# A change to a kernel

A Trainium2 kernel in raw Bass. Each change is traced through the code before it is run; then its result is given, and at the end why.

## The inputs

From the reference program:

~~~python
D_MODEL = 1024
BATCH = 1
SEQ = 256
DEPTH = 2
CTX_LEN = 256
GRID_W = 64
D_MIX = D_MODEL
DIFF_HEADS = 4
DIFF_HEAD_DIM = 32
DIFF_V_DIM = 2 * DIFF_HEAD_DIM
DIFF_WIDTH = DIFF_HEADS * DIFF_V_DIM
HGRN_HEADS = 4
HGRN_K = 128
HGRN_V = 128
HGRN_WIDTH = HGRN_HEADS * HGRN_V
HGRN_CHUNK = 32
SWA_Q_HEADS = 4
SWA_KV_HEADS = 2
SWA_GROUP = SWA_Q_HEADS // SWA_KV_HEADS
SWA_HEAD_DIM = 64
SWA_WIDTH = SWA_Q_HEADS * SWA_HEAD_DIM
WINDOW = 128
Q_BLOCK = 128
D_FF = 2816
N_EXPERTS = 8
TOP_K = 2
ROPE_BASE = 10000.0
NORM_EPS = 1e-6
IN_SIZES = (DIFF_WIDTH,) * 3 + (HGRN_WIDTH,) * 5 + (SWA_WIDTH, SWA_KV_HEADS * SWA_HEAD_DIM, SWA_KV_HEADS * SWA_HEAD_DIM)
D_IN = sum(IN_SIZES)
N_DENSE = (DEPTH + 1) // 2
N_MOE = DEPTH // 2
F32 = jnp.float32
kernel_name = 'hymba_style_diffusion_hybrid_trunk'
_drawn_inputs = setup_inputs
def setup_inputs(seed: int = 0) -> dict:
    key = jax.random.key(seed)
    ks = jax.random.split(key, 24)
    nrm = lambda k, shape, s: jax.random.normal(k, shape, F32) * s
    gain = lambda k, shape: 1.0 + 0.02 * jax.random.normal(k, shape, F32)
    return {
        'x': nrm(ks[0], (BATCH, SEQ, D_MODEL), 1.0),
        'c': nrm(ks[1], (BATCH, D_MODEL), 1.0),
        'ctx': nrm(ks[2], (BATCH, CTX_LEN, D_MODEL), 1.0),
        'c_ctx': nrm(ks[3], (D_MODEL,), 1.0),
        'ada_w': nrm(ks[4], (DEPTH, D_MODEL, 6 * D_MODEL), 0.5 * D_MODEL ** -0.5),
        'ada_b': nrm(ks[5], (DEPTH, 6 * D_MODEL), 0.02),
        'norm_mix_g': gain(ks[6], (DEPTH, D_MODEL)),
        'norm_ffn_g': gain(ks[7], (DEPTH, D_MODEL)),
        'w_in': nrm(ks[8], (DEPTH, D_MODEL, D_IN), D_MODEL ** -0.5),
        'w_out': nrm(ks[9], (DEPTH, D_MIX, D_MODEL), D_MIX ** -0.5),
        'diff_qk_norm_g': gain(ks[10], (DEPTH, 2, DIFF_HEAD_DIM)),
        'diff_lambda': nrm(ks[11], (DEPTH, 4, DIFF_HEAD_DIM), 0.1),
        'diff_subln_g': gain(ks[12], (DEPTH, DIFF_V_DIM)),
        'hgrn_lb_logits': nrm(ks[13], (2, DEPTH, HGRN_WIDTH), 0.5),
        'hgrn_norm_g': gain(ks[14], (DEPTH, HGRN_V)),
        'swa_qk_norm_g': gain(ks[15], (DEPTH, 2, SWA_HEAD_DIM)),
        'swa_sink': nrm(ks[16], (DEPTH, SWA_Q_HEADS), 0.5),
        'ffn_w1': nrm(ks[17], (N_DENSE, D_MODEL, D_FF), D_MODEL ** -0.5),
        'ffn_w3': nrm(ks[18], (N_DENSE, D_MODEL, D_FF), D_MODEL ** -0.5),
        'ffn_w2': nrm(ks[19], (N_DENSE, D_FF, D_MODEL), D_FF ** -0.5),
        'moe_router': nrm(ks[20], (N_MOE, D_MODEL, N_EXPERTS), D_MODEL ** -0.5),
        'moe_w1': nrm(ks[21], (N_MOE, N_EXPERTS, D_MODEL, D_FF), D_MODEL ** -0.5),
        'moe_w3': nrm(ks[22], (N_MOE, N_EXPERTS, D_MODEL, D_FF), D_MODEL ** -0.5),
        'moe_w2': nrm(ks[23], (N_MOE, N_EXPERTS, D_FF, D_MODEL), D_FF ** -0.5),
    }
def setup_inputs(seed=0):
    import zlib
    import numpy as np
    out = dict(_drawn_inputs(seed))
    spreads = {}
    factors = {'norm_mix_g': 6.389,
     'norm_ffn_g': 3.872,
     'diff_qk_norm_g': 8.0,
     'diff_lambda': 2.712,
     'diff_subln_g': 50.52,
     'hgrn_lb_logits': 8.0,
     'hgrn_norm_g': 6.904,
     'swa_qk_norm_g': 8.0,
     'swa_sink': 8.0}
    for name, (base, spread) in spreads.items():
        noise = np.random.default_rng([zlib.crc32(name.encode()), seed]).standard_normal(out[name].shape)
        drawn = base * np.exp(spread * noise) if base else spread * noise
        out[name] = jnp.asarray(drawn.astype(out[name].dtype))
    for name, factor in factors.items():
        out[name] = (out[name] * factor).astype(out[name].dtype)
    return out
~~~

## The kernel

This version passes the check below. Parts that the changes do not touch are left out, as marked.

~~~python
from contextlib import ExitStack
import math
import numpy as np
import concourse.bass as bass
import concourse.mybir as mybir
F32 = mybir.dt.float32
U8 = mybir.dt.uint8
BF16 = mybir.dt.bfloat16
I32 = mybir.dt.int32
ALU = mybir.AluOpType
ACT = mybir.ActivationFunctionType
AX = mybir.AxisListType
P = 128
D = 1024
KC = D // P
NT = 4
CTX_TILES, LAT_TILES = (0, 1), (2, 3)
DEPTH = 2
D_IN = 3840
D_FF = 2816
FC = D_FF // P
# ... lines 22 to 24 left out
WINDOW = 128
NH = 4
# ... lines 27 to 35 stand in the diff
    k = np.zeros((P, K_ALL), np.float32)
    def put(name, a):
        a = np.asarray(a, np.float32)
        k[:a.shape[0], K_AT[name]:K_AT[name] + a.shape[1]] = a
# ... lines 40 to 46 left out
    for dim, kc, ks in ((32, K_C32, K_S32), (64, K_C64, K_S64)):
# ... lines 48 to 50 left out
        for half, pos in enumerate((row, col)):
# ... lines 52 to 57 left out
        put(ks, s.reshape(2, P, dim).transpose(1, 0, 2).reshape(P, 2 * dim))
    swa = np.zeros((P, 2, P), np.float32)
    for b in range(2):
# ... lines 61 to 71 stand in the diff
    for n, m in enumerate(LEVELS):
        same = s // (2 * m) == t // (2 * m)
# ... lines 74 to 76 left out
def bc(ap, axis, n):
    ap = ap.unsqueeze(axis)
    shape = list(ap.shape)
    shape[axis] = n
    return ap.to_broadcast(shape)
def trunk(nc, t):
    ctx = ExitStack()
    with ctx:
        def sb(name, shape, dt=F32):
            return ctx.enter_context(nc.sbuf_tensor(name, shape, dt))
        sems = {}
        def S(name):
            if name not in sems:
                sems[name] = ctx.enter_context(nc.semaphore(name))
            return sems[name]
        X = sb("X", [P, NT, D])
        GATE = sb("GATE", [P, 2, 2, D])
        K = sb("K", [P, K_ALL])
# ... lines 95 to 101 stand in the diff
        QKG = sb("QKG", [P, DEPTH, 2, 32])
        SUBG = sb("SUBG", [P, DEPTH, 64])
        HNG = sb("HNG", [P, DEPTH, 128])
        SQKG = sb("SQKG", [P, DEPTH, 2, 64])
        SINK = sb("SINK", [P, DEPTH, NH])
        NSINK = sb("NSINK", [P, DEPTH, NH])
        LBL = sb("LBL", [P, 2, DEPTH, NH])
        LBT = sb("LBT", [P, 6, 2, NH])
# ... lines 110 to 116 stand in the diff
        def kc(name, w=None):
            return K[:, K_AT[name]:K_AT[name] + (w or K_WIDTH[name])]
        ident = kc(K_ID)
        def A(at, *shape):
            n = int(np.prod(shape))
            a = int(at * 256)
            v = ARENA[:, a:a + n]
            names = "abcde"[:len(shape)]
            if len(shape) == 1:
                return v
            return v.rearrange(f"p ({' '.join(names)}) -> p {' '.join(names)}", **dict(zip(names[1:], shape[1:])))
        ST = [A(0, NH, 512), A(8, NH, 512)]
# ... lines 129 to 135 left out
        V = A(72, NT, 512)
        G = A(80, NT, 512)
        AQK = A(88, NT, 512)
        AV = A(96, NT, 256)
        CQKV = A(100, NT, 512)
# ... lines 141 to 147 left out
        EX = A(24, 4, 2, 512)
        AT = A(40, 2, 512)
# ... lines 150 to 160 stand in the diff
            return v[:, 0], v[:, 1]
        ACTH, ACTL = parts(16, 44, FC, 512)
        HTH, HTL = parts(113, 16, KC, 512)
        MTH, MTL = parts(0, 16, KC, 512)
        WSPLIT = [parts(61 + 16 * i, 16, KC, 512) for i in range(2)]
        HSPLIT = [parts(145 + 8 * i, 8, KC // 2, 512) for i in range(2)]
# ... lines 167 to 173 stand in the diff
            "s_kt": 6, "s_kd": 6, "s_kv": 6, "s_st": 6 * NH, "s_o": NT, "t_tp": 7,
            "a_msk": 2 * 2 * NH, "o_gated": 2 * NT,
# ... lines 176 to 179 left out
        for step in ("s", "mx", "nb", "exp", "r", "ratio", "p", "pt", "at", "pv", "o"):
# ... lines 181 to 190 stand in the diff
        def rows_of(v):
            return v.rearrange("p k n -> p (k n)").rearrange("p (c n) -> p c n", n=D)
        def item(key, place, pieces, used, split=False, part=lambda v: v):
# ... lines 194 to 200 stand in the diff
                free[b] = used
            if split:
                kind = "H" if place[0] == "H" else "W"
                users = slot_users[kind]
                hi, lo = (HSPLIT if kind == "H" else WSPLIT)[len(users) % 2]
                it["number"] = len(slot_users["H"]) + len(slot_users["W"]) + 1
                it["hi"], it["lo"] = part(hi), part(lo)
                it["slot_free"] = users[-2] if len(users) >= 2 else None
                for b in BLOCKS[place]:
                    free[b] = ("split_lo", it["number"])
                if kind == "H":
                    free[2 + len(users) % 2] = used
                users.append(used)
        def cols(w, a, n):
            return w.rearrange("(k p) n -> p k n", p=P)[:, :, a:a + n]
        def proj_units(L):
            out = []
            lat = LAT_TILES if L == DEPTH - 1 else range(NT)
            for key, kind, c0, w, eng in (
# ... lines 220 to 222 left out
                    ("bg", "N", C_BG, 512, "act"), ("av", "N", C_AV, 256, "dve")):
# ... lines 224 to 231 stand in the diff
        FFN_ITEMS += [("w2", n) for n in range(6)]
        SPLIT_ITEMS = [key for key in FFN_ITEMS if key[0] != "ada"]
        FFN_LOADS = [SPLIT_ITEMS[0], ("ada", 1, 0), SPLIT_ITEMS[1]]
        for j in range(1, 12):
            FFN_LOADS += [SPLIT_ITEMS[j + 1], ("ada", 1, j)]
# ... lines 237 to 244 stand in the diff
                last = max(i for i, u in enumerate(units) if u[0] == key)
                if key == "c":
                    pieces = [(slice(64 * n, 64 * n + 64), cols(t["w_in"][L], C_C + 64 * h, 64))
                              for n, h in enumerate((0, 2, 1, 3))]
                    pieces.append((slice(256, 512), cols(t["w_in"][L], C_C + 256, 256)))
# ... lines 250 to 255 stand in the diff
                    item(("out", L, h, half), f"H{half}",
                         [(slice(0, 512), cols(t["w_out"][L], 512 * h, 512)[:, 4 * half:4 * half + 4, :])],
                         ("out_half", 2 * L + h + 1) if half == 0 else ("out_mm", since(L, "out_mm") + n_out * (h + 1)),
                         split=True)
            if L == 0:
                for key in FFN_LOADS:
                    n = key[-1]
                    place = {"w1": "R0", "w3": "R0", "ada": "R1", "w2": f"R{n % 2}"}[key[0]]
                    if key[0] == "ada":
                        ada_item(1, n, place)
                    elif key[0] == "w2":
                        rows = min(4 * P, D_FF - 4 * P * n)
                        src = t["ffn_w2"][0][4 * P * n:4 * P * n + rows, :].rearrange("(c p) n -> p c n", p=P)
                        item(key, place, [(None, src)], ("ffn_y_mm", n + 1), split=True,
                             part=lambda v, r=rows // P: v[:, 0:2 * r, :])
# ... lines 271 to 275 left out
        def raw_full(eng, key):
            it = items[key]
            eng.wait_ge(S(f"ring_full_{it['place']}"), it["full"])
            return it["raw"]
        def act_split(act, key):
# ... lines 281 to 283 left out
            act.activation(it["hi"], raw, ACT.Copy).then_inc(S("split_hi"), 1)
# ... lines 285 to 292 left out
        def gate(L, which, r):
            return GATE[:, which, r, :] if L == 0 else GATE[:, 0, 1 - which, :]
        ENG = ("pe", "act", "dve", "pool")
        stage_count = {e: 0 for e in ENG}
        def stage_end(eng, me):
            eng.drain().then_inc(S(f"{me}_stage_done"), 1)
            stage_count[me] += 1
            for other in ENG:
                if other != me:
                    eng.wait_ge(S(f"{other}_stage_done"), stage_count[me])
        def rng(L):
            return (0, 1) if L < DEPTH - 1 else (1,)
# ... lines 305 to 381 stand in the diff
                act.wait_ge(S(n + "tp"), KC * v + k + 1)
                for r in sorted({x // 2 for x in tt}):
                    act.activation(HT[:, k, 256 * r:256 * r + 256], B(k % 4)[:, 256 * r:256 * r + 256], ACT.Identity,
                                   bias=MT[:, L, 3 * which, k, r:r + 1],
                                   scale=MT[:, L, 3 * which + 1, k, r:r + 1]).then_inc(S(n + "ht_act"), 1)
        def pool_norm(pool, L, which):
# ... lines 388 to 393 stand in the diff
        def dve_norm(dve, L, which):
            n, tt, v = "norm_", norm_tiles(L, which), 2 * L + which
# ... lines 396 to 401 stand in the diff
                dve.wait_ge(S(n + "tp"), KC * v + k + 1)
                for r in sorted({x // 2 for x in tt}):
                    dve.tensor_scalar(HT[:, k, 256 * r:256 * r + 256], B(k % 4)[:, 256 * r:256 * r + 256],
                                      MT[:, L, 3 * which + 1, k, r:r + 1], MT[:, L, 3 * which, k, r:r + 1],
                                      ALU.mult, ALU.add).then_inc(S(n + "ht_dve"), 1)
        def pe_norm(pe, L, which):
            n, tt, v = "norm_", norm_tiles(L, which), 2 * L + which
# ... lines 409 to 414 stand in the diff
                    mm = pe.transpose(B(k % 4)[:, P * x:P * x + P], XN[:, x, P * k:P * k + P], ident)
                mm.then_inc(S(n + "tp"), 1)
        def proj_places(L):
            seen = {"act": 0, "dve": 0}
# ... lines 419 to 433 stand in the diff
                    else:
                        mm = pe.matmul(B(bank)[:, 0:w], HT[:, k, P * u:P * u + P], slot[:, k, 0:w],
                                       start=k == 0, stop=k == KC - 1)
# ... lines 437 to 442 stand in the diff
                if key == "bq":
                    act.activation(Q[:, u, :], B(bank), ACT.Silu).then_inc(S("proj_act"), 1)
                elif key == "bg":
                    act.activation(G[:, u, :], B(bank), ACT.Silu).then_inc(S("proj_act"), 1)
                else:
                    d = 0 if key == "bff" else 1
                    act.activation(FG[d][:, u, :], B(bank), ACT.Sigmoid)
                    act.activation(KE[d][:, u, :], B(bank), ACT.Sigmoid, scale=-1.0).then_inc(S("proj_act"), 1)
        def dve_proj(dve, L, keys):
            dst = {"aqk": AQK, "c": CQKV, "bi": V, "av": AV}
# ... lines 453 to 458 stand in the diff
            n = "qk_"
# ... lines 460 to 465 left out
            dve.tensor_reduce(STAT[:, 0, 0:64], TMP.rearrange("p a (g d) -> p (a g) d", d=32), AX.X, ALU.add).then_inc(S(n + "ss"), 1)
            dve.tensor_reduce(STAT[:, 0, 64:88].rearrange("p (a g) -> p a g", g=6),
                              TMP2[:, :, 0:384].rearrange("p a (g d) -> p a g d", d=64), AX.X, ALU.add).then_inc(S(n + "ss"), 1)
            dve.wait_ge(S(n + "rstd"), since(L, n + "rstd") + 2)
            dve.tensor_tensor(a3, a3, bc(STAT[:, 2, 0:64], 2, 32), ALU.mult).then_inc(S(n + "x"), 1)
            for x in range(NT):
                v = CQKV[:, x, 0:384].rearrange("p (g d) -> p g d", d=64)
                dve.tensor_tensor(v, v, bc(STAT[:, 2, 64 + 6 * x:70 + 6 * x], 2, 64), ALU.mult).then_inc(S(n + "x"), 1)
# ... lines 474 to 482 left out
        def pool_qk(pool, L):
            n = "qk_"
            pool.wait_ge(S(n + "ss"), since(L, n + "ss") + 2)
            pool.tensor_scalar(STAT[:, 1, 0:64], STAT[:, 0, 0:64], 1.0 / 32, EPS, ALU.mult, ALU.add).then_inc(S(n + "ms"), 1)
            pool.tensor_scalar(STAT[:, 1, 64:88], STAT[:, 0, 64:88], 1.0 / 64, EPS, ALU.mult, ALU.add).then_inc(S(n + "ms"), 1)
            pool.wait_ge(S(n + "ms"), since(L, n + "ms") + 2)
            pool.tensor_tensor(STAT[:, 2, 0:64], STAT[:, 1, 0:64], NEGH[:, :], ALU.pow).then_inc(S(n + "rstd"), 1)
            pool.tensor_tensor(STAT[:, 2, 64:88], STAT[:, 1, 64:88], NEGH[:, 0:24], ALU.pow).then_inc(S(n + "rstd"), 1)
            pool.wait_ge(S(n + "gained"), since(L, n + "gained") + 4)
            for x in LAT_TILES:
                for src, dim, g, kcos, ksin in ((AQK[:, x, :], 32, 16, K_C32, K_S32),
# ... lines 494 to 499 left out
                    turned = TMP2[:, x, 0:w].rearrange("p (g h b f) -> p g h b f", h=2, b=2, f=nf)
                    halves = src.rearrange("p (g h b f) -> p g h b f", h=2, b=2, f=nf)
                    sh = s.rearrange("p (h b f) -> p h b f", h=2, b=2)
                    for b in range(2):
                        pool.tensor_tensor(turned[:, :, :, b, :], halves[:, :, :, 1 - b, :],
                                           bc(sh[:, :, b, :], 1, g), ALU.mult).then_inc(S(n + "turned"), 1)
                    pool.tensor_tensor(TMP[:, x, 0:w].rearrange("p (g d) -> p g d", d=dim), v, bc(c, 1, g),
                                       ALU.mult).then_inc(S(n + "turned"), 1)
# ... lines 508 to 557 left out
        def dve_take(dve, L, d, n_level):
# ... lines 559 to 562 left out
            if n_level < 0:
                for h in range(NH):
                    src = B(4 * d + h)[:, a:].rearrange("p (x t) -> p x t", t=P)
                    dst = ST[d][:, h, a:].rearrange("p (x t) -> p x t", t=P)
                    ins = dve.tensor_tensor(dst, src, bc(ident, 1, nt), ALU.mult)
            else:
                for h in range(NH):
                    src = B(4 * d + h)[:, a:].rearrange("p (x t) -> p x t", t=P)
                    dst = ST[d][:, h, a:].rearrange("p (x t) -> p x t", t=P)
                    dve.wait_ge(S(n + "taken"), since(L, n + "taken") + n_level + 1)
                    ins = dve.copy_predicated(dst, bc(M8[:, d, n_level, :], 1, nt), src)
# ... lines 574 to 786 left out
        def dve_att(dve, L):
            n, us = "a_", units(L)
            for s in range(len(us) + 4):
                if s < len(us):
                    kind, h, x = us[s]
# ... lines 792 to 799 left out
                    else:
                        src = B(2 * (s % 2))[:, 0:nk]
                        if x in LAT_TILES:
# ... lines 803 to 806 left out
                            dst = MSK[:, w % 2, :]
# ... lines 808 to 816 left out
                            src = dst
# ... lines 818 to 821 left out
                if 1 <= s <= len(us):
                    u = s - 1
                    kind, h, x = us[u]
# ... lines 825 to 841 left out
                if s >= 4:
                    u = s - 4
                    kind, h, x = us[u]
# ... lines 845 to 872 left out
        def act_out(act, L):
# ... lines 874 to 876 left out
            for k in range(KC):
                act.wait_ge(S(n + "tp"), KC * L + k + 1)
                act.activation(MTH[:, k, a:], B(k % 4)[:, a:], ACT.Copy).then_inc(S(n + "mt_hi"), 1)
            for half in range(2):
                act_split(act, ("out", L, 1, half))
        def dve_out(dve, L):
# ... lines 883 to 892 left out
            for h in range(2):
                for j, x in enumerate(ts):
# ... lines 895 to 898 left out
                    c = slice(512 * h, 512 * h + 512)
                    dve.tensor_tensor(YT[:, i % 2, :], B(i), gate(L, 0, x // 2)[:, c], ALU.mult).then_inc(S(n + "gated"), 1)
# ... lines 901 to 915 stand in the diff
                            pe.wait_ge(S("ffn_lo"), FC - 2 if c == 0 else c + 1)
                        for x in range(NT):
                            for n, (a, w) in enumerate(((ACTH, hi), (ACTH, lo), (ACTL, hi))):
                                for h in range(2):
                                    at = D * (c - 4 * key[1]) + 512 * h
# ... lines 921 to 923 left out
                else:
# ... lines 925 to 927 left out
                    for c in range(FT[key[1]][1] // P):
# ... lines 929 to 931 left out
                        for w in (hi, lo):
                            if c == 0 and w is lo:
                                pe.wait_ge(S("split_lo"), number)
                            for k in range(KC):
                                if i == 0 and key[0] == "w1" and w is hi:
                                    pe.wait_ge(S("in_lo"), k + 1)
                                for x in (HTH, HTL) if w is hi else (HTH,):
                                    mm = pe.matmul(B(b0 + i % 3), w[:, k, P * c:P * c + P], x[:, k, :],
# ... lines 940 to 948 stand in the diff
                act.activation(HTH[:, k, :], HT[:, k, :], ACT.Copy).then_inc(S("in_hi"), 1)
            for key in FFN_ITEMS:
# ... lines 951 to 957 stand in the diff
                            act.wait_ge(S("ffn_u_mm"), i + 1)
                            if i >= 4:
                                act.wait_ge(S("ffn_lo"), i - 3)
                            act.activation(UT[:, i % 4, :], B(i % 3), ACT.Silu).then_inc(S("ffn_u"), 1)
                        else:
                            act.wait_ge(S("ffn_act"), i + 1)
                            act.activation(ACTH[:, i, :], UT[:, i % 4, :], ACT.Copy).then_inc(S("ffn_hi"), 1)
        def dve_ffn(dve):
# ... lines 966 to 968 left out
            pending = None
            for key in FFN_ITEMS:
# ... lines 971 to 983 stand in the diff
                        for i in chunks:
# ... lines 985 to 1006 left out
        UA = A(132, D_FF)
# ... lines 1008 to 1043 left out
        def dve_route(dve):
            step = [0]
            def then(ins):
                step[0] += 1
                ins.then_inc(S("r_step"), 1)
                dve.wait_ge(S("r_step"), step[0])
# ... lines 1050 to 1310 left out
        def dve_moe_last(dve):
            for j in range(4):
                v = Y[:, j // 2, 512 * (j % 2):512 * (j % 2) + 512]
                dve.tensor_tensor(v, B(4 + j), v, ALU.add).then_inc(S("y_added"), 1)
            dve.wait_ge(S("y_added"), 4)
        def dve_last(dve):
# ... lines 1317 to 1327 stand in the diff
                 (SUBG[:, :, :], t["diff_subln_g"].partition_broadcast(P)),
# ... lines 1329 to 1331 left out
        for L in range(DEPTH):
# ... lines 1333 to 1337 left out
        def dve_setup(dve):
            step = [0]
            def then(ins):
# ... lines 1341 to 1347 stand in the diff
            l0, l1 = LBL[:, :, 0, :], LBL[:, :, 1, :]
            then(dve.tensor_tensor(LBT[:, 0, :, :], l0, l1, ALU.max))
            then(dve.tensor_tensor(LBT[:, 1, :, :], l0, LBT[:, 0, :, :], ALU.subtract))
            dve.tensor_tensor(LBT[:, 2, :, :], l1, LBT[:, 0, :, :], ALU.subtract).then_inc(S("lb_ready"), 1)
            for L in range(DEPTH):
                for j in range(2):
                    then(dve.tensor_tensor(LAMV[:, L, 2 * j, :], LAMV[:, L, 2 * j, :], LAMV[:, L, 2 * j + 1, :], ALU.mult))
                    then(dve.tensor_reduce(LAM[:, L, j:j + 1], LAMV[:, L, 2 * j, :], AX.X, ALU.add))
            dve.sem_inc(S("lam_ready"), 1)
            dve.wait_ge(S("setup_exp"), 1)
            then(dve.tensor_tensor(LBT[:, 3, :, :], LBT[:, 1, :, :], LBT[:, 2, :, :], ALU.add))
            then(dve.reciprocal(LBT[:, 3, :, :], LBT[:, 3, :, :]))
            then(dve.tensor_tensor(LBT[:, 1, :, :], LBT[:, 1, :, :], LBT[:, 3, :, :], ALU.mult))
            then(dve.tensor_tensor(LBT[:, 2, :, :], LBT[:, 2, :, :], LBT[:, 3, :, :], ALU.mult))
            then(dve.tensor_tensor(LBT[:, 2, :, :], LBT[:, 2, :, :], LBT[:, 1, :, :], ALU.add))
            then(dve.tensor_tensor(LBT[:, 4, :, :], LBT[:, 2, :, :], LBT[:, 1, :, :], ALU.subtract))
            then(dve.tensor_scalar(LBT[:, 5, :, :], LBT[:, 4, :, :], -1.0, 1.0, ALU.mult, ALU.add))
            for L in range(DEPTH):
# ... lines 1366 to 1390 stand in the diff
                for dst, src in it["loads"]:
                    sp.dma_start(dst, src).then_inc(S(f"ring_full_{it['place']}"), 16)
            sp_moe(sp)
            sp.wait_ge(S("x_done"), 1)
            sp.dma_start(t["out"][0].rearrange("(a p) n -> p a n", p=P), X[:, 2:4, :]).then_inc(S("stored"), 16)
# ... lines 1396 to 1404 stand in the diff
                    if stage:
# ... lines 1406 to 1418 left out
            stage_end(pe, "pe")
            pe_moe_last(pe)
# ... lines 1421 to 1430 stand in the diff
                    if stage:
# ... lines 1432 to 1441 left out
            act_moe(act)
            stage_end(act, "act")
# ... lines 1444 to 1451 stand in the diff
                    if stage:
# ... lines 1453 to 1455 left out
                stage_end(pool, "pool")
            for _ in range(3):
# ... lines 1458 to 1467 stand in the diff
                dve_mix_in(dve, L)
                stage_end(dve, "dve")
# ... lines 1470 to 1499 left out
def kernel(**inputs):
# ... lines 1501 to 1504 left out
    k, masks = constants()
# ... lines 1506 to 1513 left out
~~~

## The check

Each version is built for the chip and then run in the instruction-level simulator with its race detector on. The run must end, and the outputs must be finite and agree with the reference within bounds. A version can fail by a data race, a semaphore race, a deadlock, NaN or inf, wrong values, a read of memory that it has not written, or a refusal by the build. The simulator fills memory that was never written with NaN and refuses most reads of bytes that still belong to an earlier tile.

## Change 1, to the kernel above

~~~diff
--- before.py
+++ after.py
@@ -27,9 +27,9 @@
 C_AQK, C_AV, C_BQ, C_BI, C_BFF, C_BFB, C_BG, C_C = 0, 512, 768, 1280, 1792, 2304, 2816, 3328
 LEVELS = [1, 2, 4, 8, 16, 32, 64]
 FT = [(0, 512), (512, 512), (1024, 512), (1536, 512), (2048, 512), (2560, 256)]
-K_ID, K_TRI, K_ONE, K_IOTA, K_C32, K_S32, K_C64, K_S64, K_SWA, K_REV, K_SELT, K_E12 = range(12)
+K_ID, K_TRI, K_ONE, K_IOTA, K_C32, K_S32, K_C64, K_S64, K_SWA, K_REV, K_SELT, K_E12, K_SEL8 = range(13)
 K_WIDTH = {K_ID: 128, K_TRI: 128, K_ONE: 128, K_IOTA: 128, K_C32: 64, K_S32: 64, K_C64: 128,
-           K_S64: 128, K_SWA: 256, K_REV: 16, K_SELT: 256, K_E12: 24}
+           K_S64: 128, K_SWA: 256, K_REV: 16, K_SELT: 256, K_E12: 24, K_SEL8: 8}
 K_AT = {k: sum(K_WIDTH[j] for j in range(k)) for k in K_WIDTH}
 K_ALL = sum(K_WIDTH.values())
 def constants():
@@ -61,11 +61,14 @@
         swa[:, b] = np.where(np.abs((b * P + i)[:, None] - ((1 - b) * P + i)[None, :]) <= WINDOW, 0.0, -1e30)
     put(K_SWA, swa.reshape(P, -1))
     put(K_REV, np.broadcast_to(np.tile(8.0 - np.arange(8), 2), (P, 16)))
-    sel = np.zeros((2, 2, P))
-    sel[0, 0] = sel[1, 1] = 1
-    put(K_SELT, sel.reshape(2, -1))
-    e12 = np.zeros((12, 12, 2))
-    e12[np.arange(12), np.arange(12)] = 1
+    sel, sel8, e12 = np.zeros((P, 2, P)), np.zeros((P, 8)), np.zeros((12, 12, 2))
+    for r in range(2):
+        for g in range(4):
+            sel[32 * g + r, r] = 1
+            sel8[32 * g + r, 2 * g + r] = 1
+        e12[np.arange(12), np.arange(12), r] = 1
+    put(K_SELT, sel.reshape(P, -1))
+    put(K_SEL8, sel8)
     put(K_E12, e12.reshape(12, -1))
     m8 = np.zeros((P, 2, len(LEVELS), P), np.float32)
     s, t = i[:, None], i[None, :]
@@ -95,7 +98,7 @@
         M8 = sb("M8", [P, 2, len(LEVELS), P], U8)
         ARENA = sb("ARENA", [P, 161 * 256])
         MT = sb("MT", [P, DEPTH, 6, KC, 2])
-        SC = sb("SC", [P, KC, 2])
+        SC = sb("SC", [P, KC, 32])
         CIN = sb("CIN", [P, KC, 2])
         GMIX = sb("GMIX", [P, DEPTH, KC])
         GFFN = sb("GFFN", [P, DEPTH, KC])
@@ -110,7 +113,7 @@
         LAM = sb("LAM", [P, DEPTH, 6])
         ROUT = sb("ROUT", [P, KC, N_EXP])
         NEGH = sb("NEGH", [P, 64])
-        STAT = sb("STAT", [P, 4, 96])
+        STAT = sb("STAT", [P, 3, 96])
         PS = ctx.enter_context(nc.psum_tensor("PS", [P, 8, 512], F32))
         def B(i):
             return PS[:, i, :]
@@ -150,11 +153,11 @@
         MSK = A(44, 2, 512)
         OT = A(48, NT, 512)
         AST = A(56, 6, 32, 2)
-        LAMV = A(0, DEPTH, 4, 32)
+        LAMV = A(68, DEPTH, 4, 32)
         MASKF = A(60, 2 * len(LEVELS) * P)
         YT = A(24, 2, 512)
-        ADAB = A(101, 512)
-        MROW = A(103, 2, 512)
+        ADAB = [A(124, 512), A(101, 512)]
+        MROW = [A(126, 512), A(103, 512)]
         def parts(at, kib, *shape):
             v = ARENA[:, 256 * at:256 * (at + kib)].bitcast(BF16).rearrange(
                 "p (h a b) -> p h a b", h=2, b=shape[-1])
@@ -167,7 +170,6 @@
         UT = A(93, 4, 512)
         FTMP = A(61, 8, 512)
         in_layer0 = {
-            "adab_loaded": 16, "ada_mm": 12, "ada_row": 12, "ada_spread": 12, "ada_cp": 12,
             "proj_mm": 8 * NT, "proj_act": 4 * NT, "proj_dve": 4 * NT,
             "qk_sq": 2, "qk_ss": 2, "qk_ms": 2, "qk_rstd": 2, "qk_x": 1 + NT, "qk_gained": 4, "qk_turned": 12,
             "qk_rotated": 4,
@@ -181,10 +183,11 @@
             in_layer0["a_" + step] = 2 * NH * NT
         def since(L, name):
             return L * in_layer0[name]
-        RAW_AT = {"R0": A(129, KC, 512), "R1": A(145, KC, 512), "E0": A(0, KC, 512), "E1": A(16, KC, 512),
+        RAW_AT = {"R0": A(129, KC, 512), "R1": A(145, KC, 512), "E0": A(40, KC, 512), "E1": A(72, KC, 512),
+                  "E2": A(24, KC, 512),
                   "H0": A(129, KC // 2, 512), "H1": A(137, KC // 2, 512)}
-        BLOCKS = {"R0": (0, 1), "R1": (2, 3), "E0": (4,), "E1": (5,), "H0": (0,), "H1": (1,)}
-        free = {}
+        BLOCKS = {"R0": (0, 1), "R1": (2, 3), "E0": (4,), "E1": (5,), "E2": (6,), "H0": (0,), "H1": (1,)}
+        free = {6: ("norm_tp", KC)}
         loads = {place: 0 for place in RAW_AT}
         slot_users = {"W": [], "H": []}
         items = {}
@@ -194,7 +197,8 @@
             loads[place] += 16 * len(pieces)
             it = dict(place=place, full=loads[place], raw=part(RAW_AT[place]),
                       place_free=sorted({free[b] for b in BLOCKS[place] if b in free}),
-                      loads=[(RAW_AT[place][:, :, where] if where else rows_of(part(RAW_AT[place])), src)
+                      loads=[(ada_view(RAW_AT[place]) if where == "ada" else
+                              RAW_AT[place][:, :, where] if where else rows_of(part(RAW_AT[place])), src)
                              for where, src in pieces])
             items[key] = it
             for b in BLOCKS[place]:
@@ -224,8 +228,12 @@
                 for u in (lat if key == "bg" else range(4)):
                     out.append((key, u, kind, c0, w, eng))
             return out
+        def ada_view(v):
+            return v.rearrange("p k n -> p (k n)").rearrange("p (k n) -> p k n", n=2048)
         def ada_item(L, j, place):
-            item(("ada", L, j), place, [(slice(0, 512), cols(t["ada_w"][L], 512 * j, 512))], ("ada_mm", 12 * L + j + 1))
+            i, kk = divmod(j, 4)
+            src = t["ada_w"][L].rearrange("(k p) n -> p k n", p=P)[:, 2 * kk:2 * kk + 2, 2048 * i:2048 * i + 2048]
+            item(("ada", L, j), place, [("ada", src)], ("ada_mm", 12 * L + j + 1))
         FFN_ITEMS = []
         for n in range(len(FT)):
             FFN_ITEMS += [("w1", n), ("ada", 1, 2 * n), ("w3", n), ("ada", 1, 2 * n + 1)]
@@ -237,8 +245,8 @@
         FFN_LOADS += SPLIT_ITEMS[13:]
         for L in range(DEPTH):
             if L == 0:
-                for j in range(12):
-                    ada_item(0, j, ("R0", "R1", "E0", "E1")[j % 4])
+                for j in range(4):
+                    ada_item(0, j, ("R0", "R1", "E0", "E1")[j])
             units = proj_units(L)
             for g, key in enumerate(dict.fromkeys(u[0] for u in units)):
                 c0, w = next((u[3], u[4]) for u in units if u[0] == key)
@@ -250,6 +258,9 @@
                 else:
                     pieces = [(slice(0, w), cols(t["w_in"][L], c0, w))]
                 item((key, L), f"R{g % 2}", pieces, ("proj_mm", since(L, "proj_mm") + last + 1))
+                if L == 0 and 1 <= g < 5:
+                    for j in (2 * g + 2, 2 * g + 3):
+                        ada_item(0, j, ("E2", "E1")[j % 2])
             n_out = NT if L == 0 else 2
             for h in range(2):
                 for half in range(2):
@@ -305,77 +316,92 @@
         def tiles(L):
             return range(NT) if L < DEPTH - 1 else LAT_TILES
         block = ctx.enter_context(nc.Block())
-        def ada_banks(L, j):
-            return (j % 2, 2) if L == 0 else (6, 7)
+        ADA_ACC = 7
+        def ada_steps(L, i):
+            turned = [("turned", 0, 0)]
+            if i == 0:
+                return turned
+            return turned + [("gate", 2 * (i - 1) + half, r) for half in range(2) for r in rng(L)]
+        def ada_bank(L, i):
+            return 7 if (L, i) in ((0, 1), (0, 2)) else 6
+        ada_first, count = {}, 0
+        for L in range(DEPTH):
+            for i in range(3):
+                ada_first[L, i] = count
+                count += len(ada_steps(L, i))
+        def ada_end(L, i):
+            return ada_first[L, i] + len(ada_steps(L, i))
         def pe_ada_mm(pe, L, j):
-            w = raw_full(pe, ("ada", L, j))
-            if j == 0:
-                pe.wait_ge(S("adab_loaded"), 16 * (L + 1))
-            if j >= 2 - L:
-                pe.wait_ge(S("ada_row"), 12 * L + j - 1 + L)
-            ps = B(ada_banks(L, j)[0])[0:2, :]
-            e12 = K[0:12, K_AT[K_E12] + 2 * j:K_AT[K_E12] + 2 * j + 2]
-            pe.matmul(ps, e12, ADAB[0:12, :], start=True, stop=False)
-            for k in range(KC):
-                mm = pe.matmul(ps, SC[:, k, :], w[:, k, :], start=False, stop=k == KC - 1)
+            i, kk = divmod(j, 4)
+            w = ada_view(raw_full(pe, ("ada", L, j)))
+            ps = B(ADA_ACC)
+            if kk == 0:
+                if 3 * L + i >= 1:
+                    pe.wait_ge(S("ada_row"), 3 * L + i)
+                if (L, i) in ((0, 2), (1, 0)):
+                    pe.wait_ge(S("ada_cp"), ada_first[L, i])
+            for n in range(2):
+                for g in range(4):
+                    mm = pe.matmul(ps[32 * g:32 * g + 32, :], SC[:, 2 * kk + n, :], w[:, n, 512 * g:512 * g + 512],
+                                   start=kk == 0 and n == 0, stop=False)
+            if kk == 3:
+                if i == 0:
+                    pe.wait_ge(S("adab_loaded"), 16 * (L + 1))
+                for g in range(4):
+                    at = K_AT[K_E12] + 2 * (4 * i + g)
+                    mm = pe.matmul(ps[32 * g:32 * g + 2, :], K[0:12, at:at + 2], ADAB[L][0:12, :], start=False, stop=True)
             mm.then_inc(S("ada_mm"), 1)
-        def pe_ada_spread(pe, L, j):
-            pe.wait_ge(S("ada_row"), 12 * L + j + 1)
-            if j >= 1:
-                pe.wait_ge(S("ada_cp"), 12 * L + j)
-            b = ada_banks(L, j)[1]
-            if j // 2 in (2, 5):
-                for r in rng(L):
-                    sel = K[0:2, K_AT[K_SELT] + P * r:K_AT[K_SELT] + P * r + P]
-                    mm = pe.matmul(B(b + r * (1 - L)), sel, MROW[0:2, j % 2, :], start=True, stop=True)
+        def act_ada_row(act, L, i):
+            act.wait_ge(S("ada_mm"), 12 * L + 4 * i + 4)
+            if 3 * L + i >= 1:
+                act.wait_ge(S("ada_spread"), ada_first[L, i])
+            act.activation(MROW[L], B(ADA_ACC), ACT.Copy).then_inc(S("ada_row"), 1)
+        def pe_ada_spread(pe, L, i, step):
+            kind, g, r = ada_steps(L, i)[step]
+            n, b = ada_first[L, i] + step, ada_bank(L, i)
+            if step == 0:
+                pe.wait_ge(S("ada_row"), 3 * L + i + 1)
+            if n >= 1:
+                pe.wait_ge(S("ada_cp"), n)
+            if kind == "turned":
+                for c in range(4):
+                    mm = pe.matmul(B(b)[:, 8 * c:8 * c + 8], MROW[L][:, P * c:P * c + P], kc(K_SEL8), start=True, stop=True)
             else:
-                for c in range(4):
-                    mm = pe.matmul(B(b)[:, 2 * c:2 * c + 2], MROW[0:2, j % 2, P * c:P * c + P],
-                                   ident[0:2, 0:2], start=True, stop=True)
+                rows = slice(32 * g, 32 * g + 2)
+                sel = K[rows, K_AT[K_SELT] + P * r:K_AT[K_SELT] + P * r + P]
+                mm = pe.matmul(B(b), sel, MROW[L][rows, :], start=True, stop=True)
             mm.then_inc(S("ada_spread"), 1)
-        def act_ada_row(act, L, j):
-            act.wait_ge(S("ada_mm"), 12 * L + j + 1)
-            if j >= 2:
-                act.wait_ge(S("ada_spread"), 12 * L + j - 1)
-            act.activation(MROW[0:2, j % 2, :], B(ada_banks(L, j)[0])[0:2, :], ACT.Copy).then_inc(S("ada_row"), 1)
-        def dve_ada_cp(dve, L, j):
-            m, half = j // 2, j % 2
-            c = slice(512 * half, 512 * half + 512)
-            b = ada_banks(L, j)[1]
-            dve.wait_ge(S("ada_spread"), 12 * L + j + 1)
-            if m in (2, 5) and L == 0:
-                dve.tensor_copy(GATE[:, m // 3, :, c], PS[:, b:b + 2, :]).then_inc(S("ada_cp"), 1)
-            elif m in (2, 5):
-                dve.tensor_copy(gate(L, m // 3, 1)[:, c], B(b)).then_inc(S("ada_cp"), 1)
-            else:
-                dve.tensor_copy(MT[:, L, m, 4 * half:4 * half + 4, :],
-                                B(b)[:, 0:8].rearrange("p (c r) -> p c r", r=2)).then_inc(S("ada_cp"), 1)
-        def dve_ada_gain(dve, L):
-            dve.wait_ge(S("ada_cp"), 12 * L + 12)
-            for m, g in ((1, GMIX), (4, GFFN)):
-                dve.scalar_tensor_tensor(out=MT[:, L, m, :, :], in0=MT[:, L, m, :, :], scalar=1.0,
-                                         in1=bc(g[:, L, :], 2, 2), op0=ALU.add, op1=ALU.mult)
-        def pe_ada(pe):
-            for j in range(13):
-                if j < 12:
-                    pe_ada_mm(pe, 0, j)
-                if j >= 1:
-                    pe_ada_spread(pe, 0, j - 1)
-        def act_ada(act):
-            for j in range(12):
-                act_ada_row(act, 0, j)
-        def dve_ada(dve):
-            for j in range(12):
-                dve_ada_cp(dve, 0, j)
-            dve_ada_gain(dve, 0)
+        def dve_ada_cp(dve, L, i, step):
+            kind, g, r = ada_steps(L, i)[step]
+            b = ada_bank(L, i)
+            dve.wait_ge(S("ada_spread"), ada_first[L, i] + step + 1)
+            if kind == "gate":
+                half = g % 2
+                dve.tensor_copy(gate(L, i - 1, r)[:, 512 * half:512 * half + 512], B(b)).then_inc(S("ada_cp"), 1)
+                return
+            src = B(b)[:, 0:32].rearrange("p (c m h r) -> p m h c r", c=4, m=2, h=2)
+            for m in {0: (0, 1), 1: (3,), 2: (4,)}[i]:
+                ins = dve.tensor_copy(MT[:, L, m, :, :].rearrange("p (h c) r -> p h c r", h=2), src[:, m % 2])
+            ins.then_inc(S("ada_cp"), 1)
+        def dve_ada_gain(dve, L, m):
+            g = {1: GMIX, 4: GFFN}[m]
+            dve.wait_ge(S("ada_cp"), ada_first[L, 0 if m == 1 else 2] + 1)
+            dve.scalar_tensor_tensor(out=MT[:, L, m, :, :], in0=MT[:, L, m, :, :], scalar=1.0, in1=bc(g[:, L, :], 2, 2),
+                                     op0=ALU.add, op1=ALU.mult).then_inc(S("ada_gained"), 1)
         def norm_tiles(L, which):
             return list(range(NT)) if which == 0 else list(tiles(L))
         def act_norm(act, L, which):
             n, tt, v = "norm_", norm_tiles(L, which), 2 * L + which
             for x in tt:
+                if v == 0 and x % 2 == 0:
+                    act.wait_ge(S("ctx_loaded" if x == 0 else "x_loaded"), 16)
                 act.activation(A(0, D), X[:, x, :], ACT.Square,
                                accum_out=STAT[:, 0, x:x + 1]).then_inc(S(n + "ss"), 1)
                 act.wait_ge(S(n + "ss"), 4 * v + tt.index(x) + 1)
+            if v == 0:
+                act_setup(act)
+                act_ada_row(act, 0, 0)
+                act.wait_ge(S("ada_gained"), 1)
             if v == 1:
                 act_split(act, SPLIT_ITEMS[0])
             for k in range(1, KC, 2):
@@ -388,6 +414,8 @@
             n, tt, v = "norm_", norm_tiles(L, which), 2 * L + which
             a, b = tt[0], tt[-1] + 1
             pool.wait_ge(S(n + "ss"), 4 * v + len(tt))
+            if v == 0:
+                pool.wait_ge(S("filled"), 2)
             pool.tensor_scalar(STAT[:, 1, a:b], STAT[:, 0, a:b], 1.0 / D, EPS, ALU.mult, ALU.add).then_inc(S(n + "ms"), 1)
             pool.wait_ge(S(n + "ms"), v + 1)
             pool.tensor_tensor(STAT[:, 2, a:b], STAT[:, 1, a:b], NEGH[:, 0:b - a], ALU.pow).then_inc(S(n + "rstd"), 1)
@@ -396,6 +424,11 @@
             dve.wait_ge(S(n + "rstd"), v + 1)
             for x in tt:
                 dve.tensor_scalar(XN[:, x, :], X[:, x, :], STAT[:, 2, x:x + 1], None, ALU.mult).then_inc(S(n + "xn"), 1)
+            if v == 0:
+                dve_setup(dve)
+                dve_ada_cp(dve, 0, 0, 0)
+                dve_ada_gain(dve, 0, 1)
+                dve.wait_ge(S("ada_gained"), 1)
             if v == 1:
                 dve_split(dve, SPLIT_ITEMS[0])
             for k in range(0, KC, 2):
@@ -409,6 +442,8 @@
             nr = len({x // 2 for x in tt})
             pe.wait_ge(S(n + "xn"), 4 * v + len(tt))
             for k in range(KC):
+                if v == 0 and k == 4:
+                    pe_ada_spread(pe, 0, 0, 0)
                 if k >= 4:
                     pe.wait_ge(S(n + ("ht_act" if k % 2 else "ht_dve")), 8 * v + nr * ((k - 4) // 2 + 1))
                 for x in tt:
@@ -419,15 +454,25 @@
             for key, u, kind, c0, w, eng in proj_units(L):
                 i = seen[eng]
                 seen[eng] += 1
-                yield key, u, kind, w, eng, (0 if eng == "act" else 4) + i % 4, i
+                yield key, u, kind, w, eng, i % 4 if eng == "act" else 4 + i % 3, i
+        ADA_IN_PROJ = {}
+        for j in range(4, 12):
+            ADA_IN_PROJ.setdefault((2, 3, 4, 5, 9, 10, 11, 12)[j - 4], []).append(("mm", j))
+        for i, at in ((1, 6), (2, 13)):
+            for step in range(5):
+                ADA_IN_PROJ.setdefault(at + step // 2, []).append(("spread", i, step))
         def pe_proj(pe, L):
             last = None
-            for key, u, kind, w, eng, bank, i in proj_places(L):
+            for n, (key, u, kind, w, eng, bank, i) in enumerate(proj_places(L)):
+                if L == 0:
+                    for what, *args in ADA_IN_PROJ.get(n, ()):
+                        (pe_ada_mm if what == "mm" else pe_ada_spread)(pe, 0, *args)
                 if key != last:
                     slot = raw_full(pe, (key, L))
                     last = key
-                if i >= 4:
-                    pe.wait_ge(S(f"proj_{eng}"), since(L, f"proj_{eng}") + i - 3)
+                banks = 4 if eng == "act" else 3
+                if i >= banks:
+                    pe.wait_ge(S(f"proj_{eng}"), since(L, f"proj_{eng}") + i - banks + 1)
                 for k in range(KC):
                     if kind == "T":
                         mm = pe.matmul(B(bank), slot[:, k, P * u:P * u + P], HT[:, k, :], start=k == 0, stop=k == KC - 1)
@@ -437,6 +482,8 @@
                 mm.then_inc(S("proj_mm"), 1)
         def act_proj(act, L):
             for n, (key, u, kind, w, eng, bank, i) in enumerate(proj_places(L)):
+                if L == 0 and n in (6, 13):
+                    act_ada_row(act, 0, 1 if n == 6 else 2)
                 if eng != "act":
                     continue
                 act.wait_ge(S("proj_mm"), since(L, "proj_mm") + n + 1)
@@ -453,6 +500,11 @@
             for n, (key, u, kind, w, eng, bank, i) in enumerate(proj_places(L)):
                 if key not in keys:
                     continue
+                if L == 0 and n in (7, 15):
+                    for step in range(5):
+                        dve_ada_cp(dve, 0, 1 if n == 7 else 2, step)
+                    if n == 15:
+                        dve_ada_gain(dve, 0, 4)
                 dve.wait_ge(S("proj_mm"), since(L, "proj_mm") + n + 1)
                 dve.tensor_copy(dst[key][:, u, :], B(bank)[:, 0:w]).then_inc(S("proj_dve"), 1)
         def dve_qk(dve, L):
@@ -901,15 +953,17 @@
                     dve.wait_ge(S(n + "gated"), since(L, n + "gated") + i + 1)
                     dve.tensor_tensor(X[:, x, c], X[:, x, c], YT[:, i % 2, :], ALU.add).then_inc(S(n + "added"), 1)
         def pe_ffn(pe):
-            pending = None
+            pending = []
             for key in FFN_ITEMS:
                 if key[0] == "ada":
                     pe_ada_mm(pe, 1, key[2])
-                    pending = key[2]
+                    if key[2] % 4 == 3:
+                        pending = [(key[2] // 4, step) for step in range(len(ada_steps(1, key[2] // 4)))]
                 elif key[0] == "w2":
                     if key[1] == 0:
-                        pe_ada_spread(pe, 1, 11)
-                        pe.wait_ge(S("ada_cp"), 24)
+                        for i, step in pending:
+                            pe_ada_spread(pe, 1, i, step)
+                        pe.wait_ge(S("ada_cp"), ada_end(1, 2))
                     hi, lo = (v.rearrange("p k n -> p (k n)") for v in pe_parts(pe, key))
                     for c in range(4 * key[1], min(4 * key[1] + 4, FC)):
                         if c == 0 or c >= 20:
@@ -940,9 +994,9 @@
                                                    start=k == 0 and w is hi and x is HTH,
                                                    stop=k == KC - 1 and w is lo)
                         mm.then_inc(S(sem), 1)
-                        if pending is not None:
-                            pe_ada_spread(pe, 1, pending)
-                            pending = None
+                        if pending:
+                            i_ada, step = pending.pop(0)
+                            pe_ada_spread(pe, 1, i_ada, step)
         def act_ffn(act):
             for k in range(KC):
                 act.wait_ge(S("norm_ht_act" if k % 2 else "norm_ht_dve"), 8 + 2 * (k // 2 + 1))
@@ -951,7 +1005,8 @@
                 if key in SPLIT_ITEMS[:-1]:
                     act_split(act, SPLIT_ITEMS[SPLIT_ITEMS.index(key) + 1])
                 if key[0] == "ada":
-                    act_ada_row(act, 1, key[2])
+                    if key[2] % 4 == 3:
+                        act_ada_row(act, 1, key[2] // 4)
                 elif key[0] != "w2":
                     for i in range(4 * key[1], min(4 * key[1] + 4, FC)):
                         if key[0] == "w1":
@@ -971,13 +1026,14 @@
                 if key in SPLIT_ITEMS[:-1]:
                     dve_split(dve, SPLIT_ITEMS[SPLIT_ITEMS.index(key) + 1])
                 if key[0] == "ada":
-                    pending = key[2]
-                    if pending == 11:
-                        dve_ada_cp(dve, 1, pending)
-                        dve_ada_gain(dve, 1)
-                elif key[0] != "w2":
+                    if key[2] % 4 == 3:
+                        pending = key[2] // 4
+                else:
                     if pending is not None:
-                        dve_ada_cp(dve, 1, pending)
+                        for step in range(len(ada_steps(1, pending))):
+                            dve_ada_cp(dve, 1, pending, step)
+                        if pending != 1:
+                            dve_ada_gain(dve, 1, 1 if pending == 0 else 4)
                         pending = None
                     if key[0] == "w3":
                         chunks = range(4 * key[1], min(4 * key[1] + 4, FC))
@@ -1317,11 +1373,7 @@
             dve.tensor_tensor(Y, Y, gate(1, 1, 1).unsqueeze(1).to_broadcast([P, 2, D]), ALU.mult).then_inc(S("y_gated"), 1)
             dve.wait_ge(S("y_gated"), 1)
             dve.tensor_tensor(X[:, 2:4, :], X[:, 2:4, :], Y, ALU.add).then_inc(S("x_done"), 1)
-        SMALL = [(K[:, :], t["consts"]), (MASKF, t["masks"]),
-                 (X[:, 0:2, :], t["ctx"][0].rearrange("(a p) n -> p a n", p=P)),
-                 (X[:, 2:4, :], t["x"][0].rearrange("(a p) n -> p a n", p=P)),
-                 (CIN[:, :, 0:1], t["c_ctx"].rearrange("(k p a) -> p k a", p=P, a=1)),
-                 (CIN[:, :, 1:2], t["c"].rearrange("a (k p) -> p k a", p=P)),
+        SMALL = [(MASKF, t["masks"]),
                  (ROUT[:, :, :], t["moe_router"][0].rearrange("(k p) e -> p k e", p=P)),
                  (QKG[:, :, :, :], t["diff_qk_norm_g"].partition_broadcast(P)),
                  (LAMV[:, :, :, :], t["diff_lambda"].partition_broadcast(P)),
@@ -1341,7 +1393,6 @@
                 step[0] += 1
                 ins.then_inc(S("setup_step"), 1)
                 dve.wait_ge(S("setup_step"), step[0])
-            then(dve.memset(NEGH[:, :], -0.5))
             dve.wait_ge(S("small_loaded"), 16 * len(SMALL))
             then(dve.tensor_copy(M8.rearrange("p a b c -> p (a b c)"), MASKF))
             then(dve.tensor_scalar(NSINK[:, :, :], SINK[:, :, :], -1.0, None, ALU.mult))
@@ -1366,25 +1417,38 @@
                 lam_init = 0.8 - 0.6 * math.exp(-0.3 * L)
                 then(dve.tensor_tensor(LAM[:, L, 4:5], LAM[:, L, 3:4], LAM[:, L, 2:3], ALU.subtract))
                 then(dve.tensor_scalar(LAM[:, L, 5:6], LAM[:, L, 4:5], -lam_init, None, ALU.add))
+        def dve_fill(dve):
+            dve.memset(SC[:, :, :], 0.0).then_inc(S("filled"), 1)
+            dve.memset(NEGH[:, :], -0.5).then_inc(S("filled"), 1)
+        def act_load(act):
+            for dst, src in SMALL:
+                act.dma_start(dst, src, allow_slow_non_contiguous=True).then_inc(S("small_loaded"), 16)
+        def act_silu_c(act):
+            act.wait_ge(S("filled"), 1)
+            act.wait_ge(S("cin_loaded"), 32)
+            act.activation(SC[:, :, 0:2], CIN[:, :, :], ACT.Silu).then_inc(S("sc_ready"), 1)
         def act_setup(act):
-            act.wait_ge(S("small_loaded"), 16 * len(SMALL))
-            act.activation(SC[:, :, :], CIN[:, :, :], ACT.Silu)
             act.wait_ge(S("lb_ready"), 1)
             act.wait_ge(S("lam_ready"), 1)
             act.activation(LAM[:, :, 2:4], LAM[:, :, 0:2], ACT.Exp)
             act.activation(LBT[:, 1:3, :, :], LBT[:, 1:3, :, :], ACT.Exp).then_inc(S("setup_exp"), 1)
-        ADA_STAGE = (1, 9)
-        MOE_STAGE = 9 * DEPTH
+        FFN_STAGE = 7
+        MOE_STAGE = 16
         @block.sync
         def _(sp):
-            for dst, src in SMALL:
-                sp.dma_start(dst, src, allow_slow_non_contiguous=True).then_inc(S("small_loaded"), 16)
+            for r, src in enumerate((t["c_ctx"].rearrange("(k p a) -> p k a", p=P, a=1),
+                                     t["c"].rearrange("a (k p) -> p k a", p=P))):
+                sp.dma_start(CIN[:, :, r:r + 1], src, allow_slow_non_contiguous=True).then_inc(S("cin_loaded"), 16)
+            sp.dma_start(X[:, 0:2, :], t["ctx"][0].rearrange("(a p) n -> p a n", p=P)).then_inc(S("ctx_loaded"), 16)
+            sp.dma_start(X[:, 2:4, :], t["x"][0].rearrange("(a p) n -> p a n", p=P)).then_inc(S("x_loaded"), 16)
+            sp.dma_start(K[:, :], t["consts"]).then_inc(S("consts_loaded"), 16)
             for key, it in items.items():
                 if key[0] == "ada" and key[2] == 0:
                     L = key[1]
-                    for other in ENG:
-                        sp.wait_ge(S(f"{other}_stage_done"), ADA_STAGE[L])
-                    sp.dma_start(ADAB[0:12, :], t["ada_b"][L].rearrange("(a n) -> a n", n=512)).then_inc(
+                    if L == 1:
+                        for other in ENG:
+                            sp.wait_ge(S(f"{other}_stage_done"), FFN_STAGE)
+                    sp.dma_start(ADAB[L][0:12, :], t["ada_b"][L].rearrange("(a n) -> a n", n=512)).then_inc(
                         S("adab_loaded"), 16)
                 for sem, value in it["place_free"]:
                     sp.wait_ge(S(sem), value)
@@ -1396,9 +1460,10 @@
             sp.wait_ge(S("stored"), 16)
         @block.tensor
         def _(pe):
-            stage_end(pe, "pe")
-            pe_ada(pe)
-            stage_end(pe, "pe")
+            pe.wait_ge(S("consts_loaded"), 16)
+            pe.wait_ge(S("sc_ready"), 1)
+            for j in range(4):
+                pe_ada_mm(pe, 0, j)
             for L in range(DEPTH):
                 for stage in (lambda e, l: pe_norm(e, l, 0), pe_mix_in, pe_states, pe_qkt,
                               pe_att, None, pe_out):
@@ -1421,10 +1486,8 @@
             stage_end(pe, "pe")
         @block.scalar
         def _(act):
-            act_setup(act)
-            stage_end(act, "act")
-            act_ada(act)
-            stage_end(act, "act")
+            act_load(act)
+            act_silu_c(act)
             for L in range(DEPTH):
                 for stage in (lambda e, l: act_norm(e, l, 0), act_proj, act_states, act_qkt,
                               act_att, None, act_out):
@@ -1444,8 +1507,6 @@
             stage_end(act, "act")
         @block.gpsimd
         def _(pool):
-            stage_end(pool, "pool")
-            stage_end(pool, "pool")
             for L in range(DEPTH):
                 for stage in (lambda e, l: pool_norm(e, l, 0), pool_mix_in, None,
                               None, lambda e, l: pool_post(e, l, "hp", 128), lambda e, l: pool_post(e, l, "dp", 64), None):
@@ -1458,10 +1519,7 @@
                 stage_end(pool, "pool")
         @block.vector
         def _(dve):
-            dve_setup(dve)
-            stage_end(dve, "dve")
-            dve_ada(dve)
-            stage_end(dve, "dve")
+            dve_fill(dve)
             for L in range(DEPTH):
                 dve_norm(dve, L, 0)
                 stage_end(dve, "dve")
~~~

### Trace

1. The diff, in order:
- Constants: adds `K_SEL8` (8 columns), and spreads `sel` over partitions 32g+r.
- `SC` becomes [P, KC, 32] and `STAT` becomes [P, 3, 96].
- Arena: `LAMV` moves to 68, `ADAB` and `MROW` become pairs at 124/126 and 101/103. `E0` moves to 40, `E1` to 72, and `E2` at 24 is new, freed by `("norm_tp", KC)`.
- Ada weights: each item covers two k chunks and 2048 columns. Items 4 to 11 are loaded between the projection weights.
- Ada protocol: bank 7 accumulates, `ada_steps` gives 1, 5, 5 steps in layer 0, and `ada_row`, `ada_spread`, `ada_cp`, `ada_gained` are recounted.
- Norm hunks: setup and ada group 0 run inside the first norm.
- Projection hunks: DVE banks are 4 to 6, and ada groups 1 and 2 run between units on PE, ACT and DVE.
- FFN hunks: pending steps follow each group.
- Loads: x, ctx, c and consts get their own semaphores; the small loads go out from ACT. The two opening stages go away, so `FFN_STAGE` is 7 and `MOE_STAGE` 16.

2. Space. K is 1456 columns = 5824 bytes. X and GATE are 32768, M8 1792, ARENA 164864, MT 768, SC 1024. CIN, GMIX and GFFN are 192. QKG, SUBG, HNG and SQKG are 3072. SINK, NSINK and LBL are 128, LBT 192, LAM 48, ROUT 256, NEGH 256, STAT 1152.
The total of these is 212336 bytes. The Trainium skill page on SBUF gives about 208 KiB usable. These fit, with about 500 bytes left for any allocated on omitted lines. The shown STAT rows are 0 to 2; reads of row 3 on omitted lines cannot be seen.

3. Group 0 accumulation. `for j in range(4): pe_ada_mm(pe, 0, j)` writes `ps[32 * g:32 * g + 32, :]`, with `start` at j=0, n=0 only. Each g is its own quadrant, so one start does not clear another's written bits. Stationary `SC[:, k, :]` has 32 columns, of which 30 are zeroed by `dve_fill` before `act_silu_c` (`filled` >= 1). All 128 rows of bank 7 are written before `act_ada_row` reads them. The bias matmul at kk=3 adds rows 32g and 32g+1, after `adab_loaded` 16. This closes.

4. Can group 0 deadlock inside the first norm? PE transposes k=0..3 need only `xn`. At k=4 it spreads, waiting `ada_row` >= 1. ACT reaches the row after `act_setup`, which waits `lb_ready` and `lam_ready`. DVE signals those in `dve_setup` after its `xn` work. DVE waits `setup_exp`, which ACT gives. Then `dve_ada_cp(dve, 0, 0, 0)` waits `ada_spread` >= 1, and PE gives it from k=4. Its `ada_cp` becomes 1, `ada_gained` 1, and ACT continues. `pool_norm` waits `filled` 2, met at the start. No cycle here. The scratch `A(0, D)` spans 0..4 KiB, and LAMV at 68..69 no longer meets it, while MASKF is 60..67.

5. Counts for the projection. `ada_first[0,0]` = 0, `ada_first[0,1]` = 1, `ada_first[0,2]` = 6, `ada_first[1,0]` = 11. `ADA_IN_PROJ` puts mm 4..7 at units 2..5 and mm 8..11 at units 9..12. For `(1, 6)`, `at + step // 2` gives steps 0 and 1 at unit 6, steps 2 and 3 at unit 7, and step 4 at unit 8. For `(2, 13)` it gives 13, 13, 14, 14, 15.

6. PE at unit 6. The ada entries run before the unit's own matmuls. First `pe_ada_spread(pe, 0, 1, 0)` waits `ada_row` >= 2 and `ada_cp` >= 1. ACT gives row 2 at its n=6, after `ada_mm` 8, which PE posted at unit 5. `ada_cp` is already 1. Step 0 goes out, and `ada_spread` is 2. Next `pe_ada_spread(pe, 0, 1, 1)` has n = 1 + 1 = 2 and executes `pe.wait_ge(S("ada_cp"), n)`, so it needs `ada_cp` >= 2.

7. Who raises `ada_cp` to 2? Only `dve_ada_cp(dve, 0, 1, 0)`. It is called in `dve_proj` under `if L == 0 and n in (7, 15)`, below `if key not in keys: continue`. What must DVE finish before n=7? `proj_units` appends all u of one key together (`for u in (lat if key == "bg" else range(4))`), and in layer 0 `lat` is `range(NT)`. The eight keys named by `act_proj` and `dst` at four units each give the 32 of `"proj_mm": 8 * NT`, so units 4..7 share one key. The order of the keys is on omitted lines, but both cases can be taken.

8. Case one: that key is a DVE key. The DVE call that reaches n=7 also takes n=6 first, since both have the same key. There it does `dve.wait_ge(S("proj_mm"), since(L, "proj_mm") + n + 1)`, that is `proj_mm` >= 7. The seventh increment belongs to unit 6's last matmul, which PE issues only after the spread of step 1. PE waits for `ada_cp` 2, DVE for `proj_mm` 7. `proj_mm` stands at 6 and `ada_cp` at 1.

9. Case two: the key is an ACT key. Then `continue` skips n=7 on DVE, the copies for group 1 are never issued, and `ada_cp` stays at 1. PE stops at the same wait. Both cases end in a hang, whatever the omitted order.

10. Could another increment satisfy it? Every `.then_inc(S("ada_cp"), 1)` is in `dve_ada_cp`. Its callers are the first norm (one), `dve_proj` and the FFN. Nothing else counts. ACT cannot help: after row 2 it next evacuates its own units, and it never raises `ada_cp`. The second group repeats the fault: PE at unit 13 runs step 1, wanting `ada_cp` >= 8, while DVE copies at n=15, after units 13 and 14.

11. Remaining places, briefly. `E1` at 72..88 overlaps `V` (72..80) and `G` (80..88). Item 11 is read by PE ahead of unit 12, and an evacuation waiting `proj_mm` 13 or later comes after it, since the skill states that matmuls complete in program order. Whether Q, FG or KE meet `E2` or `E0` depends on omitted lines. In the projection the DVE banks are 4 to 6, so bank 7 is left to ada; `ada_row` and `ada_cp` order its reuse. The FFN spreads pop one step after each unit, and DVE does its copies at the next w1 or w3 entry before that entry's work, so the inversion is not seen in the same form there.

12. Weighing. The first norm completes on the printed lines. The hang at unit 6 of the first projection is certain on every schedule. Possible overlaps with unseen arena tiles are unproven. The forecast is a deadlock between PE's second spread step (`ada_cp` >= 2) and DVE's wait for unit 6 (`proj_mm` >= 7).

Verdict before the run: it deadlocks (chance of passing: 4 in 100).

### Result

The version deadlocked.

~~~text
DeadlockException: Deadlock detected!
simulate(): machine quiescent with 72 timeline(s) still parked — deadlock:
  core 0 I-5641: parked on SemWait { wait: SyncWait { sync_type: semaphore, id: 112, ant_name: Some("proj_mm"), wait_mode: sem_ge_imm, wait_value: Some(9), wait_reg: None }, receive_overhead_ns: 8 }
  core 0 I-582: parked on SemWait { wait: SyncWait { sync_type: semaphore, id: 135, ant_name: Some("ada_cp"), wait_mode: sem_ge_imm, wait_value: Some(2), wait_reg: None }, receive_overhead_ns: 29 }
[cut]
~~~

## Trying a fix

Step 8: PE likely holds `ada_cp` >= 2; `proj_mm` >= 9 is likely ACT's unit 8. The list is cut. Copies must precede DVE's evacuations of units 6 and 13. Also, item 10 loads behind weights waiting `proj_mm` >= 12, yet PE reads it before unit 11: move it to 12.

~~~diff
--- before.py
+++ after.py
@@ -458,5 +458,5 @@
         ADA_IN_PROJ = {}
         for j in range(4, 12):
-            ADA_IN_PROJ.setdefault((2, 3, 4, 5, 9, 10, 11, 12)[j - 4], []).append(("mm", j))
+            ADA_IN_PROJ.setdefault((2, 3, 4, 5, 9, 10, 12, 12)[j - 4], []).append(("mm", j))
         for i, at in ((1, 6), (2, 13)):
             for step in range(5):
@@ -501,8 +501,8 @@
                 if key not in keys:
                     continue
-                if L == 0 and n in (7, 15):
+                if L == 0 and n in (6, 13):
                     for step in range(5):
-                        dve_ada_cp(dve, 0, 1 if n == 7 else 2, step)
-                    if n == 15:
+                        dve_ada_cp(dve, 0, 1 if n == 6 else 2, step)
+                    if n == 13:
                         dve_ada_gain(dve, 0, 4)
                 dve.wait_ge(S("proj_mm"), since(L, "proj_mm") + n + 1)
~~~

With three banks, units 7 and 15 need `proj_dve` 1 and 5, supplied by units 4 and 12, so DVE may hold units 6 and 13 until five copies finish. Item 10 at unit 12 follows its weights' `proj_mm` 12, and still precedes row 3. This assumes units 4 to 7 and 12 to 15 are DVE keys. Space is unchanged. Unseen arena overlaps with `E0`, `E1` or `E2`, and the layer 1 steps, remain the main risk. Chance of passing: 66 in 100.

The patched version passed the check.

The pass confirms that both inversions are gone and bears out the assumption made with the patch about left-out lines, that units 6 and 13 belong to DVE keys. It does not prove the item 10 hunk, which no run tested alone; the patched version was not run on a chip. The patch cures the fault. It gives up evacuating units 6, 13 and 14 before the copies, and item 10's place ahead of unit 11. Queueing items 10 and 11 ahead of the weights of g=4 is another place to mend the load.

## Why change 1 failed

A wait placed ahead of an engine's later work may need only increments that can be reached without that work. The projection's order of units on PE and DVE decides this. Before the change layer 0's ada work ran in an opening stage of its own, closed by `stage_end`, so no spread stood between projection units. The load has the same rule: the sync engine issues in item order, so an item must not be queued behind a wait for a unit that follows its use. These are the kernel's own semaphore waits, so a chip would hang too (not run).

The trace in hindsight. The forecast was right, by the right cause. Steps 6 to 8 decided it. Step 10 is false in "wanting `ada_cp` >= 8": `ada_first[0,2]` is 6, so step 1 has n = 7 and wants 7. Step 11 is false in "DVE does its copies at the next w1 or w3 entry": group 2 ends at `("ada", 1, 11)`, and its copies come at the first w2 entry, through the new `else`. Its spreads do not "pop one step after each unit" either: PE issues them all at the first w2 entry. The trace also missed the load cycle at item 10, though step 11 follows item 11 to its use ahead of unit 12. Steps 7 to 9 covered a key order on left-out lines by two cases; the patched version's pass settles case one, since its copies at n=6 are issued only if units 4 to 7 belong to a DVE key. The arena overlaps of `E0` and `E2` that step 11 left open brought no failure in the patched version's run, though the lines that place the other tiles are left out.

To carry over. When steps of one engine are interleaved by unit number with another engine's work, check at each unit that the other engine can reach the awaited increment using only units already issued, counting the wait it takes for the unit before. Check the queue that loads their operands in the same way.
